# A change to a kernel

A Trainium2 kernel in raw Bass. Each change is traced through the code before it is run; then its result is given, and at the end why.

## The inputs

From the reference program:

~~~python
D_MODEL = 1024
BATCH = 1
SEQ = 512
DEPTH = 2
N_MEM = 256
D_HYENA = 256
RW_HEADS = 6
RW_HEAD_DIM = 64
D_RWKV = RW_HEADS * RW_HEAD_DIM
GDN_HEADS = 6
GDN_HEAD_DIM = 64
D_GDN = GDN_HEADS * GDN_HEAD_DIM
D_MIX = D_HYENA + D_RWKV + D_GDN
HY_SHORT = 3
HY_BANDS = 16
HY_EMB = 1 + 2 * HY_BANDS
HY_FFN = 64
HY_FAST_DECAY = 0.3
HY_SLOW_DECAY = 1.5
HY_TARGET = 1e-2
RW_LORA_W = 64
RW_LORA_A = 64
RW_LORA_G = 128
RW_DECAY_SCALE = 0.606531
RW_GN_EPS = 64e-5
GDN_SHORT = 3
GDN_CHUNK = 64
XA_HEADS = 4
XA_HEAD_DIM = D_MODEL // XA_HEADS
D_FF = 2816
NORM_EPS = 1e-6
HY_COLS = 3 * D_HYENA
RW_COLS = 3 * D_RWKV + 2 * RW_LORA_W + 2 * RW_LORA_A + RW_LORA_G
GDN_COLS = 4 * D_GDN + 4 * GDN_HEADS
IN_COLS = HY_COLS + RW_COLS + GDN_COLS
kernel_name = "hybrid_hyena_rwkv7_gdn_encoder"
~~~

The reference program's inputs, by name, type and shape:

~~~text
x: float32 [1, 512, 1024]
mem: float32 [1, 256, 1024]
norm_ffn1: float32 [2, 1024]
ffn1_w1: float32 [2, 1024, 2816]
ffn1_w3: float32 [2, 1024, 2816]
ffn1_w2: float32 [2, 2816, 1024]
norm_mix: float32 [2, 1024]
w_in: float32 [2, 1024, 3864]
w_out: float32 [2, 1024, 1024]
hy_conv_w: float32 [2, 3, 768]
hy_conv_b: float32 [2, 768]
hy_freq: float32 [2, 64]
hy_w1: float32 [2, 33, 64]
hy_b1: float32 [2, 64]
hy_w2: float32 [2, 64, 64]
hy_b2: float32 [2, 64]
hy_w3: float32 [2, 64, 512]
hy_decay: float32 [2, 512]
hy_bias: float32 [2, 256]
rw_mu_prev: float32 [2, 1536]
rw_mu_next: float32 [2, 1536]
rw_w_lora: float32 [2, 2, 64, 384]
rw_w0: float32 [2, 2, 384]
rw_a_lora: float32 [2, 2, 64, 384]
rw_a0: float32 [2, 2, 384]
rw_g_lora: float32 [2, 128, 384]
rw_k_k: float32 [2, 384]
rw_k_a: float32 [2, 384]
rw_r_k: float32 [2, 384]
rw_gn_w: float32 [2, 384]
rw_gn_b: float32 [2, 384]
gdn_conv_w: float32 [2, 3, 1152]
gdn_a_log: float32 [2, 2, 6]
gdn_dt_bias: float32 [2, 2, 6]
gdn_norm_w: float32 [2, 64]
norm_xattn: float32 [2, 1024]
xa_wq: float32 [2, 1024, 1024]
xa_wk: float32 [2, 1024, 1024]
xa_wv: float32 [2, 1024, 1024]
xa_wo: float32 [2, 1024, 1024]
mem_norm: float32 [1024]
norm_ffn2: float32 [2, 1024]
ffn2_w1: float32 [2, 1024, 2816]
ffn2_w3: float32 [2, 1024, 2816]
ffn2_w2: float32 [2, 2816, 1024]
norm_final: float32 [1024]
~~~

## The kernel

This version passes the check below. Parts that the changes do not touch are left out, as marked.

~~~python
from contextlib import ExitStack
import numpy as np
import concourse.bass as bass
from concourse import mybir
F32 = mybir.dt.float32
F32R = mybir.dt.float32r
ALU = mybir.AluOpType
ACT = mybir.ActivationFunctionType
P = 128
D_MODEL, SEQ, DEPTH, N_MEM, D_FF = 1024, 512, 2, 256, 2816
KT = D_MODEL // P
TT = SEQ // P
# ... lines 13 to 15 left out
HD = 64
# ... lines 17 to 20 left out
XA_HEADS, XA_DIM = 4, 256
LEVELS = 7
# ... lines 23 to 33 left out
U_DFT = U_HYENA + 2 * HY_C
U_RWKV = U_DFT + 4
# ... lines 36 to 43 left out
UNITS = U_PAD + U_PAD % 2
# ... lines 45 to 68 left out
RWC, GDC = 13, 9
C_MEM, C_FINAL = 0, KT
_n = 0
K_ID = _cols(P)
K_ONES = _cols(P)
K_BONES = _cols(P)
K_RWTRI = _cols(2 * 2 * P)
K_GTRI = _cols(2 * P)
K_LEVEL = _cols(LEVELS * 2 * P)
K_SI = _cols(2 * 2 * P)
# ... lines 79 to 81 left out
def shape_constants():
# ... lines 83 to 88 left out
    half = P // 2
# ... lines 90 to 93 left out
        at = K_RWTRI + d * 2 * P
# ... lines 95 to 127 left out
        self.sem, self.per = sem, per
    def at(self, it, k):
        return it * self.per + k
def trunk_program(nc, xT, memT, units, cols, gcols, consts, out, dump=None, layers=DEPTH):
    ctx = ExitStack()
    with ctx:
# ... lines 134 to 141 left out
        def sig(name, per=1):
            return Signal(ctx.enter_context(nc.semaphore(name)), per)
# ... lines 144 to 152 left out
        clj = sb("clj", [P, RWC])
        eps = sb("eps", [P, 2])
        lwT, laT, lgT = (sb(n, [P, SEQ]) for n in ("lwT", "laT", "lgT"))
# ... lines 156 to 160 left out
        sc = sb("scratch", [P, 23600])
        psum = ctx.enter_context(nc.psum_tensor("psum", [P, 8, 512], F32))
        bank = [psum[:, i, :] for i in range(8)]
        ident = kon[:, K_ID:K_ID + P]
        ones = kon[:, K_ONES:K_ONES + P]
        bones = kon[:, K_BONES:K_BONES + P]
        rwtri = [[kon[:, K_RWTRI + (2 * d + e) * P:K_RWTRI + (2 * d + e + 1) * P] for e in range(2)] for d in range(2)]
        gtri = [kon[:, K_GTRI + d * P:K_GTRI + (d + 1) * P] for d in range(2)]
        strict_incl = [kon[:, K_SI + d * 2 * P:K_SI + (d + 1) * 2 * P] for d in range(2)]
        incl = [kon[:, K_SI + (2 * d + 1) * P:K_SI + (2 * d + 2) * P] for d in range(2)]
        def level_mask(m, d):
            at = K_LEVEL + (m * 2 + d) * P
            return kon[:, at:at + P]
        def over(ap, n):
            return ap.unsqueeze(1).broadcast_to([ap.shape[0], n, ap.shape[-1]])
        at = [0]
# ... lines 177 to 189 left out
        at[0] = 0
# ... lines 191 to 200 left out
        at[0] = 0
        gx, ge, gl = (carve(TT, 2 * HEADS) for _ in range(3))
        gtok = carve(TT, 2 * HEADS)
        at[0] = 0
# ... lines 205 to 210 left out
        at[0] = 0
# ... lines 212 to 215 left out
        at[0] = 4 * SEQ + TT * 512 * 2 + 512 + 256 + 2 * TT * 256
# ... lines 217 to 221 left out
        at[0] = 0
        AR = [carve(TT, 2, P) for _ in range(2)]
        KTt = [carve(SEQ) for _ in range(2)]
        BTt = [carve(SEQ) for _ in range(2)]
        Vtok = carve(TT, P)
        Btok = [carve(TT, P) for _ in range(2)]
        Ktok = [carve(TT, P) for _ in range(2)]
        gateT, bv, yo = carve(SEQ), carve(SEQ), carve(SEQ)
# ... lines 230 to 233 left out
        rwc = carve(4)
        late = at[0]
        SCB = [carve(TT, 2, P) for _ in range(4)]
        SCK = [carve(TT, 2, P) for _ in range(4)]
        X, XT, Y = ([carve(TT, P) for _ in range(4)] for _ in range(3))
        at[0] = late
        rT, kT, vT, kkr, kk, nkk, tmpA, tmpB, rk = (carve(SEQ) for _ in range(9))
        aT = [carve(SEQ) for _ in range(2)]
        sg = [carve(TT, P) for _ in range(2)]
        Pinc = [carve(TT, P) for _ in range(2)]
        Pinv = [carve(TT, P) for _ in range(2)]
        Pexc = [carve(TT, P) for _ in range(2)]
        aP, kd = ([carve(SEQ) for _ in range(2)] for _ in range(2))
        at[0] = 0
# ... lines 248 to 264 left out
        at[0] = late + 8 * TT * 2 * P
        gs1, gs2, gr1, gr2 = (carve(SEQ) for _ in range(4))
        at[0] = 0
# ... lines 268 to 274 left out
        at[0] = FB * SEQ + 4 * UNIT
        oT = carve(KT, SEQ)
        full = [sig(f"unit_loaded_in_slot{i}", 16 * UNITS // 2) for i in range(2)]
        free = sig("unit_used", UNITS)
        consts_in = sig("constants_loaded")
        eps_set = sig("eps_set")
# ... lines 281 to 287 stand in the diff
        xv_ps = sig("mem_values_ready")
        f_sil, f_u, f_dn = sig("silu_ready", 2), sig("inner_ready", 2), sig("ffn_down_ready", KT)
        ws_hi, ws_lo, ws_done = (sig(n, SPLIT_UNITS) for n in ("unit_hi_ready", "unit_lo_ready", "unit_products_done"))
        as_f, as_hi, as_lo = (sig(n, KT) for n in ("normed_ready", "source_hi_ready", "source_lo_ready"))
# ... lines 292 to 299 left out
        hy_tp = sig("hyena_u_turned", 2)
        sp_ps, sp_sb, sp_pr, sp_y = sig("spectra_ready", 8), sig("spectra_copied", 8), sig("product_ready", 2), sig("hyena_y_ready", 2)
        rw_ps, rw_base, rw_cols = sig("rwkv_projected", 8), sig("rwkv_base_ready", 3), sig("rwkv_columns_ready", 1)
        rw_a, rw_w0, rw_sig = sig("rwkv_rates_ready", 2), sig("rwkv_w0_added", 2), sig("rwkv_decay_ready", 2)
# ... lines 304 to 310 stand in the diff
            half=sig("inv_start_product", 4), xt=sig("inv_xt_ready", 4 * LEVELS),
            xps=sig("inv_x_turned", 4 * (LEVELS - 1)), x=sig("inv_x_ready", 4 * (LEVELS - 1)),
            yps=sig("inv_lx_product", 4 * (LEVELS - 1)), y=sig("inv_lx_ready", 4 * (LEVELS - 1)),
            xtps=sig("inv_xy_product", 4 * (LEVELS - 1)))
        scan_sig = dict(
# ... lines 316 to 337 left out
        def turn_of(l, mixer, j):
            return (l * 2 + mixer) * PAIRS + j
        def settle(eng):
            eng.sem_inc(passed.sem, 1)
        def join(eng, name, it, k, idle=False):
            s = J[name]
            if idle:
                eng.sem_inc(s.sem, 1)
            else:
                eng.drain().then_inc(s.sem, 1)
            eng.wait_ge(s.sem, s.at(it, 4 * k))
            settle(eng)
        def landed(l, n, later=0):
            return l * full[n % 2].per + 16 * (n // 2 + 1) + later * 16
        block = ctx.enter_context(nc.Block())
        @block.sync
        def _(sp):
# ... lines 355 to 359 left out
            with sp.Fori(0, layers * UNITS // 2, 1) as n2:
                n = n2 * 2
                for s in range(2):
                    sp.wait_ge(free.sem, n + (s + 1))
                    sp.dma_start(ring[s][:, :], units[bass.ds(n + s, 1), :, :].rearrange("a p n -> (a p) n")).then_inc(full[s].sem, 16)
            sp.wait_ge(J["norm"].sem, J["norm"].at(4 * layers + 2, 0))
# ... lines 366 to 368 left out
        def _(pe):
            mm = pe.matmul
            def used(n=1):
                pe.drain().then_inc(free.sem, n)
            def norm(it, src_sq, n_tok):
# ... lines 374 to 378 left out
            def project(dst, slot, half, src, l, unit, done, width=SEQ):
                w = ring[slot][:, half * KT * P:(half + 1) * KT * P].rearrange("p (k c) -> p k c", k=KT)
                pe.wait_ge(full[(unit) % 2].sem, landed(l, unit))
# ... lines 382 to 397 left out
            def ffn(l, which, n0, source):
# ... lines 399 to 433 left out
            def lora(l):
# ... lines 435 to 454 left out
            def hyena_filter(l):
                w = ring[U_FILTER % 2]
                pe.wait_ge(full[(U_FILTER) % 2].sem, landed(l, U_FILTER))
# ... lines 458 to 474 left out
            def hyena(l):
# ... lines 476 to 486 left out
                for part, flt in ((0, kplus), (1, kminus)):
                    unit = U_DFT + part
                    pe.wait_ge(full[(unit) % 2].sem, landed(l, unit))
# ... lines 490 to 498 left out
                pe.wait_ge(full[(U_DFT + 2) % 2].sem, landed(l, U_DFT + 2))
                pe.wait_ge(full[(U_DFT + 3) % 2].sem, landed(l, U_DFT + 3))
# ... lines 501 to 509 left out
            def invert(turn, LT):
                s = iv
                L1 = LEVELS - 1
                for g in range(4):
                    pe.wait_ge(s["xt"].sem, s["xt"].at(turn, g + 1))
# ... lines 515 to 517 left out
                for m in range(L1):
                    for g in range(4):
                        pe.wait_ge(s["x"].sem, s["x"].at(turn, 4 * m + g + 1))
# ... lines 521 to 523 left out
                    for g in range(4):
                        pe.wait_ge(s["y"].sem, s["y"].at(turn, 4 * m + g + 1))
# ... lines 526 to 528 left out
                    if m < L1 - 1:
                        for g in range(4):
                            pe.wait_ge(s["xt"].sem, s["xt"].at(turn, 4 * (m + 1) + g + 1))
# ... lines 532 to 534 left out
            def scan(turn, A, R, V, LK, MB, MK, Bt, Kt_, Zs, Ts, Us):
                s = scan_sig
                pe.wait_ge(s["z0"].sem, s["z0"].at(turn, 1))
                for c in range(TT):
                    for d in range(2):
                        t = c if d == 0 else TT - 1 - c
                        if c:
                            pe.wait_ge(s["z"][d].sem, s["z"][d].at(turn, c))
# ... lines 543 to 552 left out
                    for d in range(2):
                        t = c if d == 0 else TT - 1 - c
                        pe.wait_ge(s["t"][d].sem, s["t"][d].at(turn, c + 1))
                        for hh in range(2):
                            r = slice(hh * HD, hh * HD + HD)
                            last = mm(bank[6 + d][:, r], XT[2 * d + hh][:, t, :], Ts[d][:, r], start=True, stop=True)
                        last.then_inc(s["ups"][d].sem, 1)
                    for d in range(2):
                        t = c if d == 0 else TT - 1 - c
                        pe.wait_ge(s["u"][d].sem, s["u"][d].at(turn, c + 1))
                        if c < TT - 1:
                            for hh in range(2):
                                r = slice(hh * HD, hh * HD + HD)
                                last = mm(bank[6 + d][r, P:P + HD], Bt[d](t)[:, r], Us[d][:, r], start=True, stop=Kt_ is None)
                                if Kt_ is not None:
                                    last = mm(bank[6 + d][r, P:P + HD], Kt_[d][:, t, r], V[:, t, r], start=False, stop=True)
                            last.then_inc(s["zps"][d].sem, 1)
                        for hh in range(2):
                            r = slice(hh * HD, hh * HD + HD)
                            g = 2 * d + hh
                            o = bank[4 + d][r, t * P:(t + 1) * P]
                            mm(o, Us[d][:, r], MB[g](t), start=False, stop=MK is None)
                            if MK is not None:
                                mm(o, V[:, t, r], MK[g](t), start=False, stop=True)
            def rwkv(l, j):
                it = l * PAIRS + j
# ... lines 579 to 623 stand in the diff
                                r = slice(hh * HD, hh * HD + HD)
                                last = mm(bank[4 * hh + n][:, e * 256:(e + 1) * 256], src[r, t * P:(t + 1) * P],
# ... lines 626 to 632 stand in the diff
                     [lambda t, g=g: SCK[g][:, t, 0, :] for g in range(4)],
                     [lambda t, g=g: SCB[g][:, t, 1, :] for g in range(4)],
                     [lambda t, g=g: SCK[g][:, t, 1, :] for g in range(4)],
                     [lambda t, d=d: Btok[d][:, t, :] for d in range(2)], Ktok, Z, Tt, Ut)
                pe.drain().then_inc(rw_fin[0].sem, 1)
                pe.wait_ge(rw_fin[1].sem, rw_fin[1].at(it, 1))
# ... lines 639 to 645 stand in the diff
                settle(pe)
                for g in range(4):
                    mm(bank[4 + g][:, :], selj[0:2 * HEADS, g, :], gsumT[0:2 * HEADS, :], start=True, stop=True).then_inc(gd_row.sem, 1)
                for m in range(4):
                    if m == 3:
                        for n in range(2):
                            pe.wait_ge(gd_sq.sem, gd_sq.at(it, n + 1))
                            pe.wait_ge(gd_dif.sem, gd_dif.at(it, n + 1))
                            mm(bank[4 + n][:, :], bones, (gs2, gs1)[n][:, :], start=True, stop=True).then_inc(gd_nrm.sem, 1)
                    slot = (U_GDN + m // 2) % 2
                    w = ring[slot][:, (m % 2) * KT * P:(m % 2 + 1) * KT * P].rearrange("p (k c) -> p k c", k=KT)
                    pe.wait_ge(full[(U_GDN + m // 2) % 2].sem, landed(l, U_GDN + m // 2, j))
# ... lines 658 to 660 left out
                    if m % 2:
                        used()
                pe.wait_ge(gd_qk.sem, gd_qk.at(it, 1))
                pe.wait_ge(gd_dif.sem, gd_dif.at(it, 4))
                for n, src in enumerate((gkT, gvT)):
# ... lines 666 to 692 left out
                mm(bank[0][:, :], bones, gs1[:, :], start=True, stop=True).then_inc(gd_fin[2].sem, 1)
# ... lines 694 to 703 left out
            def attention(l):
# ... lines 705 to 711 left out
                for n in range(4):
                    pe.wait_ge(full[(U_XV + n) % 2].sem, landed(l, U_XV + n))
# ... lines 714 to 766 left out
        def _(act):
            A = act.activation
            def norm(it, src, n_tok, l=None, source=None):
                for t in range(KT):
                    A(sq[:, t, 0:n_tok], src[:, t, :], ACT.Square).then_inc(n_sq.sem, 1)
                act.wait_ge(n_sum.sem, n_sum.at(it, 1))
                A(std[:, 0:n_tok], bank[7][:, 0:n_tok], ACT.Sqrt, bias=eps[:, 0:1], scale=1.0 / D_MODEL).then_inc(n_std.sem, 1)
# ... lines 774 to 776 left out
            def unit_hi(l, n, unit, later=0, inner=None):
                act.wait_ge(full[unit % 2].sem, landed(l, unit, later))
# ... lines 779 to 781 left out
                A(w_hi[n % 2], ring[unit % 2][:, :], ACT.Copy).then_inc(ws_hi.sem, 1)
            def source_hi(l, source, src, normed=None):
                for t in range(KT):
                    if normed is not None:
                        act.wait_ge(as_f.sem, as_f.at(l * 3 + normed, t + 1))
                    A(a_hi[:, t, :], src[:, t, :], ACT.Copy).then_inc(as_hi.sem, 1)
            def ffn(l, which, n0, unit, source):
# ... lines 789 to 812 left out
            def lora(l):
                for m, dst in enumerate((lwT, laT, lgT)):
# ... lines 815 to 817 left out
                    A(dst[:, :], bank[m][:, :], ACT.Copy, scale=lora_c0[:, m:m + 1]).then_inc(lo_base.sem, 1)
# ... lines 819 to 826 left out
                A(gl[:, :, :], ge[:, :, :], ACT.Ln, bias=1.0).then_inc(ga_c.sem, 1)
                act.wait_ge(ga_f.sem, ga_f.at(l, 1))
                A(gsum[:, :, :], bank[4][:, 0:TT * 12].rearrange("p (t c) -> p t c", t=TT), ACT.Copy).then_inc(ga_g.sem, 1)
# ... lines 830 to 832 left out
            def hyena_filter(l):
# ... lines 834 to 838 left out
                for t in range(TT):
                    A(filt_e[:, t, :], w[:, 640:1152], ACT.Exp, scale=kon[:, K_NEGT + t:K_NEGT + t + 1]).then_inc(fl_e.sem, 1)
# ... lines 841 to 844 left out
                A(filt_sum[:, :], bank[6][:, :], ACT.Copy).then_inc(fl_s.sem, 1)
                join(act, "filter", l, 1)
            def hyena(l):
                for c in range(HY_C):
                    for m, dst in enumerate((hx0[c], hx1, hv)):
# ... lines 850 to 853 left out
                        A(dst[:, :], bank[4 * c + m][:, :], ACT.Identity, bias=cl[:, col + 9 + m:col + 10 + m],
                          scale=cl[:, col + 3 * m + 1:col + 3 * m + 2]).then_inc(hy_base.sem, 1)
                for c in range(HY_C):
                    act.wait_ge(hy_tp.sem, hy_tp.at(l, c + 1))
                    A(utok[:, :, c * P:(c + 1) * P], bank[4 * c + 3][:, :].rearrange("p (t c) -> p t c", t=TT), ACT.Copy)
                join(act, "hyena", l, 1)
                for n in range(8):
                    act.wait_ge(sp_ps.sem, sp_ps.at(l, n + 1))
                    A(spec[:, n, :], bank[n][:, :], ACT.Copy).then_inc(sp_sb.sem, 1)
                join(act, "dft", l, 1)
            def invert(turn):
                s = iv
                for m in range(LEVELS - 1):
                    for g in range(4):
                        act.wait_ge(s["xps"].sem, s["xps"].at(turn, 4 * m + g + 1))
                        A(X[g].rearrange("p a b -> p (a b)"), bank[g][:, :], ACT.Copy).then_inc(s["x"].sem, 1)
            def scan_u(turn):
                s = scan_sig
                for c in range(TT):
                    for d in range(2):
                        act.wait_ge(s["ups"][d].sem, s["ups"][d].at(turn, c + 1))
# ... lines 875 to 921 stand in the diff
                    act.wait_ge(gd_ps.sem, gd_ps.at(it, m + 1))
                    A(dst[:, :], bank[m][:, :], ACT.Copy, scale=clj[:, 3 * m + 1:3 * m + 2]).then_inc(gd_base.sem, 1)
                def silu(m, dst):
                    act.wait_ge(gd_sh.sem, gd_sh.at(it, m + 1))
                    A(dst[:, :], dst[:, :], ACT.Silu).then_inc(gd_silu.sem, 1)
                act.wait_ge(gd_sel.sem, gd_sel.at(it, 1))
                for g in range(4):
                    d, hh = g // 2, g % 2
                    r = slice(hh * HD, hh * HD + HD)
                    act.wait_ge(gd_row.sem, gd_row.at(it, g + 1))
                    A(EG[d][r, :, :].rearrange("p a b -> p (a b)"), bank[4 + g][r, :], ACT.Exp).then_inc(gd_eg.sem, 1)
                for g in range(4):
                    if g == 2:
                        base(0, gqT)
# ... lines 936 to 938 left out
                base(1, gkT)
                silu(0, gqT)
                silu(1, gkT)
                base(2, gvT)
                for n in range(2):
                    act.wait_ge(gd_nrm.sem, gd_nrm.at(it, n + 1))
                    A((gr2, gr1)[n][:, :], bank[4 + n][:, :], ACT.Sqrt, bias=eps[:, 0:1]).then_inc(gd_std.sem, 1)
# ... lines 946 to 948 left out
                for n, dst in enumerate((GKtok, GV)):
                    act.wait_ge(gd_tp.sem, gd_tp.at(it, n + 1))
                    A(dst.rearrange("p a b -> p (a b)"), bank[7 - n][:, :], ACT.Copy).then_inc(gd_tok.sem, 1)
                for hh, dst in enumerate((gvT, go)):
                    act.wait_ge(gd_kk.sem, gd_kk.at(it, hh + 3))
                    A(dst[:, :], bank[4 + hh][:, :], ACT.Copy).then_inc(gd_kq.sem, 1)
                invert(turn_of(l, 1, j))
                act.wait_ge(gd_fin[0].sem, gd_fin[0].at(it, 1))
                A(gs2[:, :], bank[5][:, :], ACT.Copy).then_inc(gd_fin[5].sem, 1)
                act.wait_ge(gd_fin[2].sem, gd_fin[2].at(it, 1))
                A(gr1[:, :], bank[0][:, :], ACT.Sqrt, bias=eps[:, 0:1], scale=1.0 / HD).then_inc(gd_fin[3].sem, 1)
                join(act, "gdn", it, 1)
            def attention(l):
                projections(l, 1, S_XQ, U_XQ)
                for m in range(KT):
                    act.wait_ge(xk_ps.sem, xk_ps.at(l, m + 1))
                    A(kmT[:, m, :], bank[m % 4][:, 0:N_MEM], ACT.Copy).then_inc(xk_done.sem, 1)
# ... lines 966 to 969 left out
                for a in range(XA_HEADS):
                    act.wait_ge(at_mx.sem, at_mx.at(l, a + 1))
                    for t in range(TT):
                        A(prob[:, t, :], bank[t // 2][:, (t % 2) * 256:(t % 2 + 1) * 256], ACT.Exp, bias=nmx[:, t:t + 1],
                          scale=XA_DIM ** -0.5, accum_out=psm[:, t:t + 1]).then_inc(at_e.sem, 1)
                    for m in range(2):
                        act.wait_ge(at_tp.sem, at_tp.at(l, 2 * a + m + 1))
                        A(probT[:, m, :], bank[2 + m][:, :], ACT.Copy).then_inc(at_pt.sem, 1)
                    for b in range(2):
                        act.wait_ge(at_o.sem, at_o.at(l, 2 * a + b + 1))
                        A(oT[:, 2 * a + b, :], bank[4 + b][:, :], ACT.Copy).then_inc(at_od.sem, 1)
# ... lines 981 to 1014 left out
        def _(dve):
            tt_, ts_, stt = dve.tensor_tensor, dve.tensor_scalar, dve.scalar_tensor_tensor
            def norm(it, src, dst, gain, n_tok, l=None, source=None):
# ... lines 1018 to 1023 left out
                else:
                    for t in range(KT):
                        stt(sq[:, t, :], src[:, t, :], gain(t), rstd[:, 0:n_tok], ALU.mult, ALU.mult).then_inc(as_f.sem, 1)
# ... lines 1027 to 1030 left out
            def low(l, source, src, t):
                dve.wait_ge(as_hi.sem, as_hi.at(l * SPLIT_SOURCES + source, t + 1))
                tt_(a_lo[:, t, :], src[:, t, :], a_hi[:, t, :].bitcast(F32), ALU.subtract).then_inc(as_lo.sem, 1)
# ... lines 1034 to 1042 left out
            def ffn(l, which, n0, unit):
# ... lines 1044 to 1064 left out
            def taps(dst, ps, prev, nxt):
                stt(dst[:, 1:SEQ], ps[:, 0:SEQ - 1], prev, dst[:, 1:SEQ], ALU.mult, ALU.add)
                dve.drain()
                return stt(dst[:, 0:SEQ - 1], ps[:, 1:SEQ], nxt, dst[:, 0:SEQ - 1], ALU.mult, ALU.add)
            def lora(l):
# ... lines 1070 to 1072 left out
                for m, dst in enumerate((lwT, laT, lgT)):
                    dve.wait_ge(lo_base.sem, lo_base.at(l, m + 1))
                    taps(dst, bank[m], cl[:, C_LMU + m:C_LMU + m + 1], cl[:, C_LMU + 3 + m:C_LMU + 4 + m]).then_inc(lo_done.sem, 1)
# ... lines 1076 to 1083 left out
                stt(gtok[:, :, :], gtok[:, :, :], -1.0, over(nega[:, :], TT), ALU.mult, ALU.mult).then_inc(ga_e.sem, 1)
# ... lines 1085 to 1118 left out
            def hyena(l):
# ... lines 1120 to 1145 left out
                join(dve, "dft", l, 1)
            def invert(turn):
                s = iv
                for g in range(4):
                    dve.wait_ge(s["half"].sem, s["half"].at(turn, g + 1))
                    tt_(XT[g][:, :, :], Y[g][:, :, :], over(ident, TT), ALU.add).then_inc(s["xt"].sem, 1)
                for m in range(LEVELS - 1):
                    for g in range(4):
                        dve.wait_ge(s["yps"].sem, s["yps"].at(turn, 4 * m + g + 1))
                        tt_(Y[g][:, :, :], bank[g][:, :].rearrange("p (a b) -> p a b", a=TT), over(level_mask(m + 1, g // 2), TT),
                            ALU.mult).then_inc(s["y"].sem, 1)
                    for g in range(4):
                        dve.wait_ge(s["xtps"].sem, s["xtps"].at(turn, 4 * m + g + 1))
                        tt_(XT[g][:, :, :], bank[4 + g][:, :].rearrange("p (a b) -> p a b", a=TT), XT[g][:, :, :],
                            ALU.add).then_inc(s["xt"].sem, 1)
# ... lines 1161 to 1178 stand in the diff
                dve.drain()
                tt_(kk[:, :], kkr[:, :], tmpB[:, :], ALU.mult)
# ... lines 1181 to 1209 stand in the diff
                for c in range(TT):
                    for d in range(2):
                        dve.wait_ge(s["tps"][d].sem, s["tps"][d].at(turn_of(l, 0, j), c + 1))
                        dve.tensor_copy(Tt[d][:, :].rearrange("p (a b) -> p a b", a=2), psum[:, 2 * d:2 * d + 2, 0:HD]).then_inc(s["t"][d].sem, 1)
                    for d in range(2):
                        if c < TT - 1:
                            f = fac[:, d, c:c + 1] if d == 0 else fac[:, d, TT - 2 - c:TT - 1 - c]
                            dve.wait_ge(s["zps"][d].sem, s["zps"][d].at(turn_of(l, 0, j), c + 1))
                            tt_(Z[d][:, :], Z[d][:, :], bank[6 + d][:, P:P + HD], ALU.add)
# ... lines 1219 to 1221 left out
                tt_(yo[:, :], bank[4][:, :], tmpB[:, :], ALU.add).then_inc(rw_fin[1].sem, 1)
                dve.wait_ge(rw_fin[2].sem, rw_fin[2].at(it, 1))
                stt(yo[:, :], bank[0][:, :], -1.0 / HD, yo[:, :], ALU.mult, ALU.add)
                dve.drain()
                tt_(tmpA[:, :], yo[:, :], yo[:, :], ALU.mult).then_inc(rw_fin[3].sem, 1)
                dve.wait_ge(rw_gstd.sem, rw_gstd.at(it, 1))
                dve.reciprocal(tmpB[:, :], tmpB[:, :])
                dve.drain()
                stt(yo[:, :], yo[:, :], clj[:, 11:12], tmpB[:, :], ALU.mult, ALU.mult)
                dve.drain()
# ... lines 1232 to 1238 stand in the diff
                for g in range(4):
                    last_t = P - 1 if g < 2 else 0
                    dve.wait_ge(gd_eg.sem, gd_eg.at(it, g + 1))
                    row = bank[4 + g][:, :].rearrange("p (t c) -> p t c", t=TT)
# ... lines 1243 to 1245 left out
                for m, dst in enumerate((gqT, gkT, gvT)):
                    dve.wait_ge(gd_base.sem, gd_base.at(it, m + 1))
                    taps(dst, bank[m], clj[:, 3 * m:3 * m + 1], clj[:, 3 * m + 2:3 * m + 3]).then_inc(gd_sh.sem, 1)
                for d in range(2):
                    dve.memset(GZ[d][:, :], 0.0)
                for n, (dst, r_, f) in enumerate(((gkT, gr2, 1.0), (gqT, gr1, HD ** -0.5))):
# ... lines 1252 to 1260 left out
                invert(turn_of(l, 1, j))
                s = scan_sig
                dve.drain().then_inc(s["z0"].sem, 1)
                for c in range(TT):
                    for d in range(2):
                        t = c if d == 0 else TT - 1 - c
                        dve.wait_ge(s["tps"][d].sem, s["tps"][d].at(turn_of(l, 1, j), c + 1))
                        tt_(GT[d][:, :].rearrange("p (a b) -> p a b", a=2), GV[:, t, :].rearrange("p (a b) -> p a b", a=2),
                            psum[:, 2 * d:2 * d + 2, 0:HD], ALU.subtract).then_inc(s["t"][d].sem, 1)
                    for d in range(2):
                        t = c if d == 0 else TT - 1 - c
                        dve.wait_ge(s["ups"][d].sem, s["ups"][d].at(turn_of(l, 1, j), c + 1))
                        tt_(GU[d][:, :].rearrange("p (a b) -> p a b", a=2), bank[6 + d][:, 0:P].rearrange("p (a b) -> p a b", a=2),
                            btj[:, t, 2 * d:2 * d + 2].unsqueeze(2).broadcast_to([P, 2, HD]), ALU.mult).then_inc(s["u"][d].sem, 1)
                    for d in range(2):
                        if c < TT - 1:
                            t = c if d == 0 else TT - 1 - c
                            last_t = P - 1 if d == 0 else 0
                            dve.wait_ge(s["zps"][d].sem, s["zps"][d].at(turn_of(l, 1, j), c + 1))
# ... lines 1280 to 1334 left out
            with dve.Fori(0, layers, 1) as l:
                join(dve, "layer", l, 1)
                norm(l * 4 + 1, x, h, layer_gain(0), SEQ, l, A_FFN1)
                ffn(l, 0, S_FFN1, U_FFN_UP)
                norm(l * 4 + 2, x, h, layer_gain(1), SEQ)
                lora(l)
                hyena_filter(l)
                hyena(l)
                with dve.Fori(0, PAIRS, 1) as j:
                    rwkv(l, j)
                with dve.Fori(0, PAIRS, 1) as j:
                    gdn(l, j)
# ... lines 1347 to 1349 left out
                norm(l * 4 + 3, x, h, layer_gain(2), SEQ, l, A_XQ)
                attention(l)
                norm(l * 4 + 4, x, h, layer_gain(3), SEQ, l, A_FFN2)
                ffn(l, 1, S_FFN2, U_FFN2)
                if UNITS > U_PAD:
                    dve.wait_ge(full[U_PAD % 2].sem, landed(l, U_PAD))
                    dve.sem_inc(free.sem, 1)
            norm(4 * layers + 1, x, h, lambda t: gc[:, C_FINAL + t:C_FINAL + t + 1], SEQ)
# ... lines 1358 to 1366 stand in the diff
                pool.drain()
                tt_(rwc[:, 0:3], clj[:, 0:3], clj[:, 3:6], ALU.add)
# ... lines 1369 to 1385 stand in the diff
                pool.tensor_copy(selj[0:12, :, :].rearrange("p a b -> p (a b)"), kon[0:12, bass.ds(j * (4 * P) + K_SEL, 4 * P)])
                for dst, src in ((gcj, gsum), (btj, beta)):
                    for d in range(2):
                        pool.tensor_copy(dst[:, :, 2 * d:2 * d + 2], src[:, :, bass.ds(j * 2 + d * HEADS, 2)])
# ... lines 1390 to 1392 left out
                for g in range(4):
                    pool.wait_ge(gd_exp.sem, gd_exp.at(it, g + 1))
                    tt_(GDT[g][:, :, :], GDT[g][:, :, :], over(incl[g // 2], TT), ALU.mult)
# ... lines 1396 to 1398 left out
                for n, (dst, src) in enumerate(((gs2, gkT), (gs1, gqT))):
                    pool.wait_ge(gd_silu.sem, gd_silu.at(it, 2))
                    tt_(dst[:, :], src[:, :], src[:, :], ALU.mult).then_inc(gd_sq.sem, 1)
# ... lines 1402 to 1406 left out
                for g in range(4):
                    pool.wait_ge(gd_L.sem, gd_L.at(it, g + 1))
                    tt_(Y[g][:, :, :], GL[g][:, :, :], over(level_mask(0, 1 - g // 2), TT), ALU.mult).then_inc(iv["half"].sem, 1)
# ... lines 1410 to 1451 left out
def weight_units(a, l):
    out = np.zeros((UNITS, P, UNIT), np.float32)
    half = KT * P
    for which, base in ((1, U_FFN_UP), (2, U_FFN2)):
# ... lines 1456 to 1487 left out
    for name, base in (("w_out", U_WOUT), ("xa_wq", U_XQ), ("xa_wk", U_XK), ("xa_wo", U_XO)):
# ... lines 1489 to 1518 left out
        at = C_RW + RWC * j
# ... lines 1520 to 1546 left out
~~~

## The check

Each version is built for the chip and then run in the instruction-level simulator with its race detector on. The run must end, and the outputs must be finite and agree with the reference within bounds. A version can fail by a data race, a semaphore race, a deadlock, NaN or inf, wrong values, a read of memory that it has not written, or a refusal by the build. The simulator fills memory that was never written with NaN and refuses most reads of bytes that still belong to an earlier tile.

## Change 1, to the kernel above

~~~diff
--- before.py
+++ after.py
@@ -281,7 +281,7 @@
         x_in = sig("inputs_loaded")
         lay_cols = sig("layer_columns_ready")
         J = {n: sig("joined_" + n, 4 * k) for n, k in
-             dict(start=1, ffn=1, norm=1, lora=1, filter=1, hyena=1, dft=1, rwkv=5, gdn=1, proj=1, attn=1,
+             dict(start=1, ffn=1, norm=1, lora=1, filter=1, hyena=1, dft=1, rwkv=1, gdn=1, proj=1, attn=1,
                   layer=1).items()}
         n_sq, n_sum, n_std = (sig(n, k) for n, k in
                                       (("squares_ready", KT), ("square_sum_ready", 1), ("std_ready", 1)))
@@ -304,7 +304,8 @@
         rw_kk2, rw_rk = sig("rwkv_kk_squared", 1), sig("rwkv_rk_ready", 1)
         rw_g, rw_nrm, rw_std, rw_bon = sig("rwkv_sums_ready", 4), sig("rwkv_kk_norm_ready", 1), sig("rwkv_kk_std_ready", 1), sig("rwkv_bonus_ready", 1)
         rw_exp, rw_kd, rw_gstd = sig("rwkv_decays_ready", 8), sig("rwkv_kd_ready", 2), sig("rwkv_group_std_ready")
-        rw_tp = sig("rwkv_turned", 5)
+        rw_tp, rw_tok = sig("rwkv_turned", 5), sig("rwkv_tokens_ready", 5)
+        rw_op, rw_vt = sig("rwkv_operands_ready", 2), sig("rwkv_v_ready", 1)
         rw_scp, rw_scs = sig("rwkv_scores_ready", 16), sig("rwkv_scores_masked", 16)
         rw_fin = [sig(f"rwkv_finish{i}", 1) for i in range(6)]
         iv = dict(
@@ -579,45 +580,53 @@
                 s0 = U_RWKV % 2
                 s1 = 1 - s0
                 small = ring[s1][:, KT * P:2 * KT * P]
-                for m in range(3):
+                def block_of(m):
                     w = ring[(s0, s0, s1)[m]][:, (m % 2) * KT * P:(m % 2 + 1) * KT * P].rearrange("p (k c) -> p k c", k=KT)
-                    pe.wait_ge(full[(U_RWKV + m // 2) % 2].sem, landed(l, U_RWKV + m // 2, j))
                     for k in range(KT):
                         last = mm(bank[m][:, :], w[:, k, :], h[:, k, :], start=k == 0, stop=k == KT - 1)
                     last.then_inc(rw_ps.sem, 1)
-                mm(bank[3][:, :], small[:, 256:384], lgT[:, :], start=True, stop=True).then_inc(rw_ps.sem, 1)
-                for d in range(2):
-                    r = slice(d * HD, d * HD + HD)
-                    mm(bank[4 + d][:, :], small[r, 128:256], laT[r, :], start=True, stop=True).then_inc(rw_ps.sem, 1)
+                pe.wait_ge(full[(U_RWKV + 1) % 2].sem, landed(l, U_RWKV + 1, j))
                 for t in range(TT):
                     for d in range(2):
                         r = slice(d * HD, d * HD + HD)
                         last = mm(bank[6 + d][:, t * P:(t + 1) * P], lwT[r, t * P:(t + 1) * P], small[r, 0:128], start=True, stop=True)
                         if t == TT - 1:
                             last.then_inc(rw_ps.sem, 1)
-                join(pe, "rwkv", it, 1)
-                used(2)
-                pe.wait_ge(rw_kk2.sem, rw_kk2.at(it, 1))
-                mm(bank[4][:, :], bones, tmpA[:, :], start=True, stop=True).then_inc(rw_nrm.sem, 1)
-                pe.wait_ge(rw_rk.sem, rw_rk.at(it, 1))
-                mm(bank[5][:, :], bones, rk[:, :], start=True, stop=True).then_inc(rw_bon.sem, 1)
                 for d in range(2):
-                    pe.wait_ge(rw_sig.sem, rw_sig.at(it, d + 1))
+                    r = slice(d * HD, d * HD + HD)
+                    mm(bank[4 + d][:, :], small[r, 128:256], laT[r, :], start=True, stop=True).then_inc(rw_ps.sem, 1)
+                mm(bank[3][:, :], small[:, 256:384], lgT[:, :], start=True, stop=True).then_inc(rw_ps.sem, 1)
+                pe.wait_ge(full[U_RWKV % 2].sem, landed(l, U_RWKV, j))
+                block_of(1)
+                for d in range(2):
+                    pe.wait_ge(rw_sig.sem, rw_sig.at(it, 2))
                     for e in range(2):
                         for t in range(TT):
-                            last = mm(bank[2 * d + e][:, t * P:(t + 1) * P], sg[d][:, t, :], rwtri[d][e], start=True, stop=True)
+                            last = mm(bank[4 + 2 * d + e][:, t * P:(t + 1) * P], sg[d][:, t, :], rwtri[d][e], start=True, stop=True)
                         last.then_inc(rw_g.sem, 1)
-                join(pe, "rwkv", it, 2)
-                for n, src in enumerate([vT, BTt[0], BTt[1], KTt[0], KTt[1]]):
+                block_of(0)
+                used()
+                pe.wait_ge(rw_kk2.sem, rw_kk2.at(it, 1))
+                mm(bank[3][:, :], bones, tmpA[:, :], start=True, stop=True).then_inc(rw_nrm.sem, 1)
+                block_of(2)
+                used()
+                pe.wait_ge(rw_rk.sem, rw_rk.at(it, 1))
+                mm(bank[0][:, :], bones, rk[:, :], start=True, stop=True).then_inc(rw_bon.sem, 1)
+                for n, (src, b) in enumerate(((BTt[0], 4), (KTt[0], 5), (vT, 1), (BTt[1], 6), (KTt[1], 7))):
+                    if n == 2:
+                        pe.wait_ge(rw_vt.sem, rw_vt.at(it, 1))
+                    else:
+                        pe.wait_ge(rw_op.sem, rw_op.at(it, n // 3 + 1))
                     for t in range(TT):
-                        last = pe.transpose(bank[n][:, t * P:(t + 1) * P], src[:, t * P:(t + 1) * P], ident)
+                        last = pe.transpose(bank[b][:, t * P:(t + 1) * P], src[:, t * P:(t + 1) * P], ident)
                     last.then_inc(rw_tp.sem, 1)
-                join(pe, "rwkv", it, 3)
                 for d in range(2):
                     for n in range(4):
                         src = (BTt, KTt)[n // 2][d]
                         if d:
                             pe.wait_ge(rw_scs.sem, rw_scs.at(it, 2 * n + 2))
+                        else:
+                            pe.wait_ge(rw_tok.sem, rw_tok.at(it, (3, 3, 4, 5)[n]))
                         for e in range(2):
                             t = 2 * (n % 2) + e
                             for hh in range(2):
@@ -626,7 +635,6 @@
                                           AR[d][r, t, :, :].rearrange("p a b -> p (a b)"), start=True, stop=True)
                                 if e:
                                     last.then_inc(rw_scp.sem, 1)
-                join(pe, "rwkv", it, 4)
                 invert(turn_of(l, 0, j), [lambda t, g=g: SCB[g][:, t, 0, :] for g in range(4)])
                 scan(turn_of(l, 0, j), [lambda t, d=d: AR[d][:, t, 0, :] for d in range(2)],
                      [lambda t, d=d: AR[d][:, t, 1, :] for d in range(2)], Vtok,
@@ -639,7 +647,7 @@
                 mm(bank[0][:, :], bones, yo[:, :], start=True, stop=True).then_inc(rw_fin[2].sem, 1)
                 pe.wait_ge(rw_fin[3].sem, rw_fin[3].at(it, 1))
                 mm(bank[1][:, :], bones, tmpA[:, :], start=True, stop=True).then_inc(rw_fin[4].sem, 1)
-                join(pe, "rwkv", it, 5)
+                join(pe, "rwkv", it, 1)
             def gdn(l, j):
                 it = l * PAIRS + j
                 pe.wait_ge(gd_sel.sem, gd_sel.at(it, 1))
@@ -875,47 +883,46 @@
                         A(Ut[d][:, :], bank[6 + d][:, 0:P], ACT.Copy).then_inc(s["u"][d].sem, 1)
             def rwkv(l, j):
                 it = l * PAIRS + j
+                def base(n, m, dst):
+                    act.wait_ge(rw_ps.sem, rw_ps.at(it, n))
+                    A(dst[:, :], bank[m][:, :], ACT.Copy, scale=rwc[:, m:m + 1]).then_inc(rw_base.sem, 1)
                 act.wait_ge(rw_cols.sem, rw_cols.at(it, 1))
-                for m, dst in enumerate((rT, kT, vT)):
-                    act.wait_ge(rw_ps.sem, rw_ps.at(it, m + 1))
-                    A(dst[:, :], bank[m][:, :], ACT.Copy, scale=rwc[:, m:m + 1]).then_inc(rw_base.sem, 1)
-                act.wait_ge(rw_ps.sem, rw_ps.at(it, 4))
+                for d in range(2):
+                    act.wait_ge(rw_ps.sem, rw_ps.at(it, 3 + d))
+                    A(aT[d][:, :], bank[4 + d][:, :], ACT.Sigmoid, bias=clj[:, 6 + d:7 + d])
+                act.wait_ge(rw_ps.sem, rw_ps.at(it, 5))
                 A(gateT[:, :], bank[3][:, :], ACT.Copy)
                 for d in range(2):
-                    act.wait_ge(rw_ps.sem, rw_ps.at(it, 5 + d))
-                    A(aT[d][:, :], bank[4 + d][:, :], ACT.Sigmoid, bias=clj[:, 6 + d:7 + d]).then_inc(rw_a.sem, 1)
+                    act.wait_ge(rw_w0.sem, rw_w0.at(it, d + 1))
+                    A(sg[d][:, :, :], sg[d][:, :, :], ACT.Sigmoid).then_inc(rw_sig.sem, 1)
                 act.drain()
                 for d in range(2):
                     A(kd[d][:, :], aT[d][:, :], ACT.Identity, bias=rwc[:, 3:4], scale=clj[:, 9:10])
-                join(act, "rwkv", it, 1)
-                for d in range(2):
-                    act.wait_ge(rw_w0.sem, rw_w0.at(it, d + 1))
-                    A(sg[d][:, :, :], sg[d][:, :, :], ACT.Sigmoid).then_inc(rw_sig.sem, 1)
-                act.wait_ge(rw_nrm.sem, rw_nrm.at(it, 1))
-                A(tmpB[:, :], bank[4][:, :], ACT.Sqrt, bias=eps[:, 0:1]).then_inc(rw_std.sem, 1)
+                base(6, 1, kT)
                 for d in range(2):
                     last_t, first_t = (P - 1, 0) if d == 0 else (0, P - 1)
                     act.wait_ge(rw_g.sem, rw_g.at(it, 2 * d + 2))
-                    gi = bank[2 * d][:, :].rearrange("p (t c) -> p t c", t=TT)
-                    gx_ = bank[2 * d + 1][:, :].rearrange("p (t c) -> p t c", t=TT)
+                    gi = bank[4 + 2 * d][:, :].rearrange("p (t c) -> p t c", t=TT)
+                    gx_ = bank[5 + 2 * d][:, :].rearrange("p (t c) -> p t c", t=TT)
                     A(Pinc[d][:, :, :], gi, ACT.Exp, scale=-RW_DECAY_SCALE).then_inc(rw_exp.sem, 1)
                     A(Pinv[d][:, :, :], gi, ACT.Exp, scale=RW_DECAY_SCALE).then_inc(rw_exp.sem, 1)
                     A(Pexc[d][:, :, :], gx_, ACT.Exp, scale=-RW_DECAY_SCALE).then_inc(rw_exp.sem, 1)
                     A(lastP[:, d, :], gi[:, :, last_t], ACT.Exp, scale=-RW_DECAY_SCALE)
                     A(firstP[:, d, :], gx_[:, :, first_t], ACT.Exp, scale=RW_DECAY_SCALE).then_inc(rw_exp.sem, 1)
-                join(act, "rwkv", it, 2)
-                for n, dst in enumerate([Vtok, Btok[0], Btok[1], Ktok[0], Ktok[1]]):
+                base(7, 0, rT)
+                act.wait_ge(rw_nrm.sem, rw_nrm.at(it, 1))
+                A(tmpB[:, :], bank[3][:, :], ACT.Sqrt, bias=eps[:, 0:1]).then_inc(rw_std.sem, 1)
+                base(8, 2, vT)
+                for n, (dst, b) in enumerate(((Btok[0], 4), (Ktok[0], 5), (Vtok, 1), (Btok[1], 6), (Ktok[1], 7))):
                     act.wait_ge(rw_tp.sem, rw_tp.at(it, n + 1))
-                    A(dst.rearrange("p a b -> p (a b)"), bank[n][:, :], ACT.Copy)
-                join(act, "rwkv", it, 3)
-                join(act, "rwkv", it, 4, idle=True)
+                    A(dst.rearrange("p a b -> p (a b)"), bank[b][:, :], ACT.Copy).then_inc(rw_tok.sem, 1)
                 invert(turn_of(l, 0, j))
                 scan_u(turn_of(l, 0, j))
                 act.wait_ge(rw_fin[0].sem, rw_fin[0].at(it, 1))
                 A(tmpB[:, :], bank[5][:, :], ACT.Copy).then_inc(rw_fin[5].sem, 1)
                 act.wait_ge(rw_fin[4].sem, rw_fin[4].at(it, 1))
                 A(tmpB[:, :], bank[1][:, :], ACT.Sqrt, bias=eps[:, 1:2], scale=1.0 / HD).then_inc(rw_gstd.sem, 1)
-                join(act, "rwkv", it, 5)
+                join(act, "rwkv", it, 1)
             def gdn(l, j):
                 it = l * PAIRS + j
                 def base(m, dst):
@@ -1161,18 +1168,20 @@
             def rwkv(l, j):
                 it = l * PAIRS + j
                 dve.wait_ge(rw_cols.sem, rw_cols.at(it, 1))
-                for m, dst in enumerate((rT, kT, vT)):
-                    dve.wait_ge(rw_base.sem, rw_base.at(it, m + 1))
-                    taps(dst, bank[m], clj[:, m:m + 1], clj[:, 3 + m:4 + m])
                 small = ring[1 - U_RWKV % 2][:, KT * P:2 * KT * P]
                 for d in range(2):
-                    dve.wait_ge(rw_ps.sem, rw_ps.at(it, 7 + d))
+                    dve.wait_ge(rw_ps.sem, rw_ps.at(it, 1 + d))
                     tt_(sg[d][:, :, :], bank[6 + d][:, :].rearrange("p (a b) -> p a b", a=TT),
                         over(small[:, 384 + d * P:384 + (d + 1) * P], TT), ALU.add).then_inc(rw_w0.sem, 1)
+                dve.wait_ge(rw_base.sem, rw_base.at(it, 1))
+                taps(kT, bank[1], clj[:, 1:2], clj[:, 4:5])
                 dve.drain()
                 ts_(kkr[:, :], kT[:, :], clj[:, 8:9], None, ALU.mult)
-                join(dve, "rwkv", it, 1)
+                dve.drain()
                 tt_(tmpA[:, :], kkr[:, :], kkr[:, :], ALU.mult).then_inc(rw_kk2.sem, 1)
+                dve.wait_ge(rw_base.sem, rw_base.at(it, 2))
+                taps(rT, bank[0], clj[:, 0:1], clj[:, 3:4])
+                dve.drain()
                 stt(rk[:, :], rT[:, :], clj[:, 10:11], kT[:, :], ALU.mult, ALU.mult).then_inc(rw_rk.sem, 1)
                 dve.wait_ge(rw_std.sem, rw_std.at(it, 1))
                 dve.reciprocal(tmpB[:, :], tmpB[:, :])
@@ -1181,29 +1190,29 @@
                 dve.drain()
                 ts_(nkk[:, :], kk[:, :], -1.0, None, ALU.mult)
                 dve.drain()
-                dve.wait_ge(rw_bon.sem, rw_bon.at(it, 1))
-                tt_(bv[:, :], bank[5][:, :], vT[:, :], ALU.mult)
                 for d in range(2):
+                    if d:
+                        dve.wait_ge(rw_base.sem, rw_base.at(it, 3))
+                        taps(vT, bank[2], clj[:, 2:3], clj[:, 5:6]).then_inc(rw_vt.sem, 1)
+                        dve.drain()
+                        dve.wait_ge(rw_bon.sem, rw_bon.at(it, 1))
+                        tt_(bv[:, :], bank[0][:, :], vT[:, :], ALU.mult)
                     dve.wait_ge(rw_exp.sem, rw_exp.at(it, 4 * d + 4))
-                    pi, pv, px = (v[d].rearrange("p a b -> p (a b)") for v in (Pinc, Pinv, Pexc))
                     tt_(AR[d][:, :, 0, :], nkk[:, :].rearrange("p (a b) -> p a b", a=TT), Pexc[d][:, :, :], ALU.mult)
                     tt_(AR[d][:, :, 1, :], rT[:, :].rearrange("p (a b) -> p a b", a=TT), Pinc[d][:, :, :], ALU.mult)
                     dve.wait_ge(rw_kd.sem, rw_kd.at(it, d + 1))
                     tt_(BTt[d][:, :], aP[d][:, :], kk[:, :], ALU.mult)
-                    tt_(KTt[d][:, :], kd[d][:, :], pv, ALU.mult)
+                    tt_(KTt[d][:, :], kd[d][:, :], Pinv[d].rearrange("p a b -> p (a b)"), ALU.mult).then_inc(rw_op.sem, 1)
                 tt_(fac[:, 0, 0:3], lastP[:, 0, 0:3], firstP[:, 0, 1:4], ALU.mult)
                 tt_(fac[:, 1, 0:3], lastP[:, 1, 1:4], firstP[:, 1, 0:3], ALU.mult)
-                join(dve, "rwkv", it, 2)
-                join(dve, "rwkv", it, 3, idle=True)
-                for d, n, hh in np.ndindex(2, 4, 2):
-                        g = 2 * d + hh
-                        dve.wait_ge(rw_scp.sem, rw_scp.at(it, 8 * d + 2 * n + hh + 1))
-                        dst = (SCB, SCK)[n // 2][g][:, 2 * (n % 2):2 * (n % 2) + 2, :, :].rearrange("p t a b -> p t (a b)")
-                        tt_(dst, bank[4 * hh + n][:, :].rearrange("p (t c) -> p t c", t=2), over(strict_incl[d], 2),
-                            ALU.mult).then_inc(rw_scs.sem, 1)
                 for d in range(2):
                     dve.memset(Z[d][:, :], 0.0)
-                join(dve, "rwkv", it, 4)
+                for d, n, hh in np.ndindex(2, 4, 2):
+                    g = 2 * d + hh
+                    dve.wait_ge(rw_scp.sem, rw_scp.at(it, 8 * d + 2 * n + hh + 1))
+                    dst = (SCB, SCK)[n // 2][g][:, 2 * (n % 2):2 * (n % 2) + 2, :, :].rearrange("p t a b -> p t (a b)")
+                    tt_(dst, bank[4 * hh + n][:, :].rearrange("p (t c) -> p t c", t=2), over(strict_incl[d], 2),
+                        ALU.mult).then_inc(rw_scs.sem, 1)
                 invert(turn_of(l, 0, j))
                 s = scan_sig
                 dve.drain().then_inc(s["z0"].sem, 1)
@@ -1232,7 +1241,7 @@
                 stt(yo[:, :], yo[:, :], clj[:, 12:13], bv[:, :], ALU.add, ALU.add)
                 dve.drain()
                 tt_(y[:, bass.ds(j + HY_C, 1), :].rearrange("p a n -> p (a n)"), yo[:, :], gateT[:, :], ALU.mult)
-                join(dve, "rwkv", it, 5)
+                join(dve, "rwkv", it, 1)
             def gdn(l, j):
                 it = l * PAIRS + j
                 dve.wait_ge(gd_sel.sem, gd_sel.at(it, 1))
@@ -1358,9 +1367,6 @@
         @block.gpsimd
         def _(pool):
             tt_, ts_ = pool.tensor_tensor, pool.tensor_scalar
-            def invert_start(turn, LT):
-                for g in range(4):
-                    tt_(Y[g][:, :, :], LT[g], over(level_mask(0, 1 - g // 2), TT), ALU.mult).then_inc(iv["half"].sem, 1)
             def rwkv(l, j):
                 it = l * PAIRS + j
                 pool.tensor_copy(clj[:, 0:RWC], cl[:, bass.ds(j * RWC + C_RW, RWC)])
@@ -1369,17 +1375,15 @@
                 ts_(rwc[:, 3:4], clj[:, 9:10], -1.0, 1.0, ALU.mult, ALU.add)
                 pool.drain()
                 ts_(rwc[:, 0:3], rwc[:, 0:3], -1.0, 1.0, ALU.mult, ALU.add).then_inc(rw_cols.sem, 1)
+                pool.wait_ge(rw_kk2.sem, rw_kk2.at(it, 1))
+                for d in range(2):
+                    pool.wait_ge(rw_exp.sem, rw_exp.at(it, 4 * d + 2))
+                    tt_(kd[d][:, :], kd[d][:, :], kT[:, :], ALU.mult)
+                    tt_(aP[d][:, :], aT[d][:, :], Pinv[d].rearrange("p a b -> p (a b)"), ALU.mult).then_inc(rw_kd.sem, 1)
+                for g in range(4):
+                    pool.wait_ge(rw_scs.sem, rw_scs.at(it, 8 * (g // 2) + 3 + g % 2))
+                    tt_(Y[g][:, :, :], SCB[g][:, :, 0, :], over(level_mask(0, 1 - g // 2), TT), ALU.mult).then_inc(iv["half"].sem, 1)
                 join(pool, "rwkv", it, 1)
-                for d in range(2):
-                    tt_(kd[d][:, :], kd[d][:, :], kT[:, :], ALU.mult)
-                    pool.wait_ge(rw_exp.sem, rw_exp.at(it, 4 * d + 2))
-                    tt_(aP[d][:, :], aT[d][:, :], Pinv[d].rearrange("p a b -> p (a b)"), ALU.mult)
-                    pool.drain().then_inc(rw_kd.sem, 1)
-                join(pool, "rwkv", it, 2)
-                join(pool, "rwkv", it, 3, idle=True)
-                join(pool, "rwkv", it, 4, idle=True)
-                invert_start(turn_of(l, 0, j), [SCB[g][:, :, 0, :] for g in range(4)])
-                join(pool, "rwkv", it, 5)
             def gdn(l, j):
                 it = l * PAIRS + j
                 pool.tensor_copy(clj[:, 0:GDC], cl[:, bass.ds(j * GDC + C_GD, GDC)])
~~~

### Trace

1. Hunks in order.
 - Signals: `J["rwkv"]` goes from 5 joins to 1. `rw_tok` (5), `rw_op` (2) and `rw_vt` (1) are new.
 - PE: projections are reordered, the cumulative sums move to banks 4 to 7, the norm to bank 3, the bonus to bank 0 and the transposes to banks 4, 5, 1, 6, 7. `used(2)` becomes two `used()`. Joins 1 to 4 go.
 - ACT: same copies in a new order, with waits on new `rw_ps` counts, and each token copy increments `rw_tok`.
 - DVE: decay addition first, then kT, rT and vT taps. `Z` memset is moved.
 - Pool: `invert_start` is inlined with `rw_scs` waits, and the drain before `rw_kd` is gone.

2. `rw_ps` count. PE emits sg d=0 (1), d=1 (2), the aT pair (3, 4), gate (5), block 1 (6), block 0 (7), block 2 (8). ACT waits `3 + d`, 5, `base(6, 1, kT)`, `base(7, 0, rT)`, `base(8, 2, vT)`. DVE waits `1 + d`. All match, and the total of 8 equals `per`. `rw_base` goes kT 1, rT 2, vT 3, as DVE waits. The tap columns (1,4), (0,3), (2,5) equal the old `m`, `3 + m`.

3. Join arithmetic. `s.at(it, 4)` with per 4 is 4·it+4. A fifth increment needs an engine that has already passed that wait, so no foreign increment meets it. `settle` runs fewer times. No printed line waits on `passed`, and its definition is left out.

4. Ring slots. Is a slot released while still read? Slot s0 feeds blocks 1 and 0, and the first `used()` follows block 0 with a drain. Slot s1 feeds `small` and block 2, and the second follows block 2. DVE also reads `small[:, 384 ...]`, but PE has passed `rw_kk2` by then, and DVE increments that after both decay additions. Units are released in load order, U_RWKV before U_RWKV+1. Both slots' `full` waits precede their first use.

5. Banks at the start. PE now writes banks 6 and 7 first. After hyena, DVE's `join(dve, "dft", l, 1)` comes at its end. PE's own last lines of `hyena` are left out. Between turns the rwkv join closes every reader.

6. Cumulative sums into banks 4 to 7. Earlier readers are ACT's aT sigmoids (4, 5) and DVE's additions (6, 7). `pe.wait_ge(rw_sig.sem, rw_sig.at(it, 2))` stands before d=0 too. ACT reaches it after both aT sigmoids and the gate copy, and needs both `rw_w0`. Closed, and bank 3 is free for the norm as well.

7. Bank 0. Block 0 is read by ACT's base and DVE's rT taps. The bonus waits `rw_rk`, which follows the taps. Then DVE reads bank 0 for `bv`, while scores n=0 write banks 0 and 4. Is that ordered? `rw_tok` ≥ 3 gives only `rw_vt`, which is incremented before `bv`. However PE has already finished the transposes, whose n=3 waits `rw_op` at 3//3+1 = 2. DVE increments that on `KTt[1]`, after `bv`. Ordered.

8. Transposes. n=0 and 1 go to banks 4 and 5 after `rw_op` 1, for which DVE waited `rw_exp` 4, the last ACT read of those banks (`firstP`). n=2 goes to bank 1 after `rw_vt`, past the kT taps. n=3 and 4 go to banks 6 and 7 after `rw_op` 2 and so `rw_exp` 8. BTt is written just before the incrementing KTt instruction on the same queue; the Trainium skill's DMA, VectorE and PSUM material gives ScalarE and VectorE as strict FIFO, so the later completion covers the earlier one.

9. Score banks, d=0. n=0 needs banks 0 and 4 (`rw_tok` 3; Btok[0] was the first copy). n=1 needs 1 and 5 (Vtok third, Ktok[0] second). n=2 needs 2 and 6 (`rw_tok` 4; bank 2 was read by vT taps before `rw_vt`). n=3 needs 3 and 7 (`rw_tok` 5; bank 3 was read by ACT before vT's base). For d=1, `2 * n + 2` means both d=0 evacuations of banks n and 4+n. Closed.

10. Overlay at `late`, in floats. SCB[0..3] take 0 to 4096 and SCK[0..3] 4096 to 8192. X starts at 8192, XT at 10240 and Y at 12288. Of the early set, rT is 0, kT 512, vT 1024, kkr 1536, kk 2048, nkk 2560, tmpA 3072, tmpB 3584, rk 4096, aT 4608, sg 5632, Pinc 6656, Pinv 7680, Pexc 8704, aP 9728, kd 10752 to 11776. Does DVE's first score overwrite something still read?
 - SCB[0] covers rT and kT. Pool's last kT read precedes `rw_kd` 2, which DVE awaited before BTt[1].
 - SCB[1] covers vT, which PE transposed before any score.
 - SCK[0] and SCK[1] cover rk (PE, done), aT (Pool, before `rw_kd` 2) and sg[0] (PE, done).
 - d=1: kk and nkk are read by DVE only, tmpA was read by PE's norm, and Pinv[0] by Pool before `rw_kd`.
 - DVE's own reads end with KTt[1], whose `rw_op` leads through PE to `rw_scp`.
 
 X covers Pinv[1], Pexc and aP[0], and XT covers aP[1] and kd. Both are written after the scores. Y lies beyond the early set.

11. Pool. `kd` and `aT` come from ACT before its exponentials, so `rw_exp` 4d+2 covers them and Pinv. kT comes through `rw_kk2`, after drained taps. `rw_kd` now hangs on the aP instruction while kd was written one earlier. The GPSIMD page warns that instructions are no barrier between cores, yet each core finishes its share of N before N+1, and completion needs all eight. So the aP completion implies that kd landed, and neither Pool instruction reads the other's output. It holds.

12. Inverse start. Scores count n=0: 1, 2; n=1: 3, 4. SCB[0] is whole at 3, SCB[1] at 4, SCB[2] at 11, SCB[3] at 12. The waits `8 * (g // 2) + 3 + g % 2` give 3, 4, 11, 12. Can PE's inverse overwrite banks with unread scores now that join 4 is gone? It waits `xt`, and DVE produces that after all 16 evacuations in program order. Closed.

13. Same-engine reads on DVE. A drain stands after the kT taps, after kkr, after the rT taps before rk, after nkk before AR, and after the vT taps before `bv`. `fac` and `Z` are covered by `dve.drain().then_inc(s["z0"].sem, 1)`. On ACT, `act.drain()` stands between aT and kd. `sg` comes from DVE through `rw_w0`.

14. Deadlock walk. `rw_sig` needs `rw_ps` up to 5 and `rw_w0`, all issued before PE waits. `rw_kk2` needs base 6, from block 1. `rw_rk` needs base 7, which sits behind `rw_g` 4, already issued. ACT's `rw_nrm` precedes base 8, and PE issues the norm before block 2. DVE's `rw_bon` wait comes after `rw_op` 1 and base 3, and PE issues the bonus before any transpose wait. PE's `rw_vt` wait needs only DVE at d=1, which needs base 3, `rw_kd` 1 and `rw_exp` 4. No cycle.

15. Leftovers. `rw_a` loses its increments and no printed line waits on it. Three semaphores are added; the total cannot be formed. The operands are the old ones in other banks, and Pool touches SBUF only.

16. Forecast. Every removed join has a replacing chain. The riskiest new access is the n=0 score write to bank 0 against the `bv` read, closed by the transposes' `rw_op` wait at 2. The remaining risk is how the detector treats Pool's undrained `rw_kd` and the unseen use of `passed`. A pass is expected.

Verdict before the run: it passes the check (chance of passing: 86 in 100).

### Result

The version passed the check.

## Why change 1 passed

A near version failed with a data race:

~~~text
RaceCondition: Single-core race (core 0)
READ(scratch) without proper synchronization with prior op WRITE(scratch) which is Activation instruction #140, but this READ is only synchronized with Activation instructions through #139.
Prior Instruction I-4211 : ACT Activation wait:S[rwkv_projected]>=R[Activation_tmp_4208] out=[dt.float32@scratch_set+13468:[[23600, 128], [1, 512]]] in=[dt.float32@psum_set+2048:[[4096, 128], [1, 512]], dt.float32@clj_set+6:[[13, 128], [1, 1]], 1, 0] func=ActivationFunctionType.Sigmoid 
[cut]
~~~

From that version to this one:

~~~diff
--- before.py
+++ after.py
@@ -896,4 +896,5 @@
                     act.wait_ge(rw_w0.sem, rw_w0.at(it, d + 1))
                     A(sg[d][:, :, :], sg[d][:, :, :], ACT.Sigmoid).then_inc(rw_sig.sem, 1)
+                act.drain()
                 for d in range(2):
                     A(kd[d][:, :], aT[d][:, :], ACT.Identity, bias=rwc[:, 3:4], scale=clj[:, 9:10])
~~~

The reordering puts both aT sigmoids early on ACT, and `kd[d]` later reads them on the same engine. Between them stand only the gate copy and the two `sg` sigmoids, whose waits on `rw_ps` and `rw_w0` follow PE and DVE, not the aT writes. The line that orders the pair is `act.drain()` before `A(kd[d][:, :], aT[d][:, :], ACT.Identity, ...)`.

The near version lacks exactly that line. Its message names as prior write instruction #140, I-4211, a Sigmoid with bias `clj_set+6`, which is `aT[0]` (`clj[:, 6 + d:7 + d]`, d=0). The later read is cut from the message. It fits the `kd[0]` read on ACT: the only other printed reader of `aT[0]`, Pool's aP multiply, waits for `rw_exp`, which ACT instructions after #140 increment, and the one added line stands directly before the `kd` reads.

With the reader on ACT, the message and the one-line repair give the deciding rule: program order on one engine does not satisfy the detector for a read after a write. The VectorE page agrees, and reports stale same-engine reads for a ScalarE accumulator output too. For this pair on a chip: not run.

The joins that were removed are replaced by counts. The bank 0 read for `bv` precedes `rw_op` 2, on which the fourth transpose waits before any score write. `rw_kd` follows Pool's last reads of kT, aT and Pinv, and `rw_scs` reaches 3, 4, 11 and 12 when SCB[0], SCB[1], SCB[2] and SCB[3] are whole.

The trace in hindsight. The forecast was right. Step 13 holds the deciding line, "`act.drain()` stands between aT and kd", though the trace ranked the bank 0 access as riskiest; the near run shows the drain is indispensable to the detector.

Step 8 misattributes a source: "the Trainium skill's DMA, VectorE and PSUM material gives ScalarE and VectorE as strict FIFO". The PSUM and TensorE pages say so; the DMA page does not.

The recounted counts and overlay offsets agree with the code. Steps 3 and 5 rest partly on left-out lines (`passed`, the end of PE's `hyena`), and step 15 could not total semaphores. The pass settles the build and the simulator's view of Pool's undrained `rw_kd`; it settles nothing about the chip.

To carry over. When joins are removed and instructions on one engine reordered, check each same-engine read after a write for a drain or a wait from which the writer's completion follows; waits in between on other engines' signals that do not follow the write do not order that pair.
